# A change to a kernel

A Trainium2 kernel in Tile for eight cores. Each change is traced through the code before it is run; then its result is given, and at the end why.

## The inputs

From the reference program:

~~~python
D_MODEL = 1024
BATCH = 1
SEQ = 256
DEPTH = 2
CHUNK = 64
Q_BLOCK = 128
ROPE_BASE = 10000.0
EPS = 1e-6
MLA_HEADS = 8
MLA_NOPE = 64
MLA_ROPE = 32
MLA_V = 64
MLA_Q_LORA = 256
MLA_KV_LORA = 128
FOX_HEADS = 8
FOX_DIM = 64
RET_HEADS = 4
RET_QK = 256
RET_V = 512
N_GROUPS = 4
EXPERTS_PER_GROUP = 8
N_EXPERTS = N_GROUPS * EXPERTS_PER_GROUP
TOP_K = 2
D_EXPERT = 512
MOE_BLOCK = 128
N_EVEN = (DEPTH + 1) // 2
N_ODD = DEPTH // 2
EVEN_IN = MLA_Q_LORA + MLA_KV_LORA + MLA_ROPE + 3 * FOX_HEADS * FOX_DIM + FOX_HEADS
EVEN_MIX = MLA_HEADS * MLA_V + FOX_HEADS * FOX_DIM
ODD_IN = 2 * RET_HEADS * RET_QK + 2 * RET_HEADS * RET_V
ODD_MIX = RET_HEADS * RET_V
kernel_name = 'hybrid_mla_fox_retention_hmoe'
_drawn_inputs = setup_float32
def setup_float32(seed: int = 0) -> dict:
    key = jax.random.key(0)
    ks = jax.random.split(key, 24)
    nrm = lambda k, shape, fan_in: jax.random.normal(k, shape, jnp.float32) * (fan_in ** -0.5)
    gain = lambda k, shape: 1.0 + 0.02 * jax.random.normal(k, shape, jnp.float32)
    return {
        'x': jax.random.normal(ks[0], (BATCH, SEQ, D_MODEL), jnp.float32),
        'ln_mix_e': gain(ks[1], (N_EVEN, D_MODEL)),
        'w_in_e': nrm(ks[2], (N_EVEN, D_MODEL, EVEN_IN), D_MODEL),
        'ln_q_e': gain(ks[3], (N_EVEN, MLA_Q_LORA)),
        'w_uq_e': nrm(ks[4], (N_EVEN, MLA_Q_LORA, MLA_HEADS * (MLA_NOPE + MLA_ROPE)), MLA_Q_LORA),
        'ln_kv_e': gain(ks[5], (N_EVEN, MLA_KV_LORA)),
        'w_ukv_e': nrm(ks[6], (N_EVEN, MLA_KV_LORA, MLA_HEADS * (MLA_NOPE + MLA_V)), MLA_KV_LORA),
        'b_f_e': 3.0 + 0.5 * jax.random.normal(ks[7], (N_EVEN, FOX_HEADS), jnp.float32),
        'w_out_e': nrm(ks[8], (N_EVEN, EVEN_MIX, D_MODEL), EVEN_MIX),
        'ln_mix_o': gain(ks[9], (N_ODD, D_MODEL)),
        'w_in_o': nrm(ks[10], (N_ODD, D_MODEL, ODD_IN), D_MODEL),
        'w_out_o': nrm(ks[11], (N_ODD, ODD_MIX, D_MODEL), ODD_MIX),
        'ln_ffn': gain(ks[12], (DEPTH, D_MODEL)),
        'w_rg': nrm(ks[13], (DEPTH, D_MODEL, N_GROUPS), D_MODEL),
        'b_rg': 0.01 * jax.random.normal(ks[14], (DEPTH, N_GROUPS), jnp.float32),
        'w_re': nrm(ks[15], (DEPTH, D_MODEL, N_EXPERTS), D_MODEL),
        'b_re': 0.01 * jax.random.normal(ks[16], (DEPTH, N_EXPERTS), jnp.float32),
        'w_gate': nrm(ks[17], (DEPTH, N_EXPERTS, D_MODEL, D_EXPERT), D_MODEL),
        'w_up': nrm(ks[18], (DEPTH, N_EXPERTS, D_MODEL, D_EXPERT), D_MODEL),
        'w_down': nrm(ks[19], (DEPTH, N_EXPERTS, D_EXPERT, D_MODEL), D_EXPERT),
        'ln_f': gain(ks[20], (D_MODEL,)),
    }
def setup_float32(seed=0):
    import zlib
    import numpy as np
    out = dict(_drawn_inputs(seed))
    spreads = {}
    factors = {'ln_q_e': 3.503, 'ln_f': 8.715, 'b_rg': 3.245, 'b_re': 3.544}
    for name, (base, spread) in spreads.items():
        noise = np.random.default_rng([zlib.crc32(name.encode()), seed]).standard_normal(out[name].shape)
        drawn = base * np.exp(spread * noise) if base else spread * noise
        out[name] = __import__('jax').numpy.asarray(drawn.astype(out[name].dtype))
    for name, factor in factors.items():
        out[name] = (out[name] * factor).astype(out[name].dtype)
    return out
def setup_inputs():
    return {k: jnp.asarray(v).astype(jnp.bfloat16) for k, v in setup_float32(0).items()}
~~~

## The kernel

This version passes the check below. Parts that the changes do not touch are left out, as marked.

~~~python
import numpy as np
import concourse.bass as bass
from concourse import mybir
BF = mybir.dt.bfloat16
F32 = mybir.dt.float32
I32 = mybir.dt.int32
ALU = mybir.AluOpType
ACT = mybir.ActivationFunctionType
AX = mybir.AxisListType
GROUPS = [list(range(8))]
EPS = 1e-6
NEG = -1e30
C = 32
LIMIT = C
DEPTH = 4
def input_shard_spec():
    e = (None, ("core_a", "core_b", "hbm"), None, None)
    return {"w_gate": e, "w_up": e, "w_down": e}
def _const_tables():
    p = np.arange(128)
    f = {}
    f["ident"] = np.eye(128)
    f["upper"] = (p[:, None] < p[None, :]).astype(np.float32)
    f["chunkmask"] = np.where((p[None, :] // 64) <= (p[:, None] // 64), 0.0, NEG)
    f["causal"] = np.where(p[None, :] <= p[:, None], 0.0, NEG)
    f["stackI"] = (p[:, None] % 16 == p[None, :]).astype(np.float32)
    f["pair"] = ((p[:, None] % 16 == p[None, :] % 16) & (p[:, None] // 32 == p[None, :] // 32)).astype(np.float32)
    pos = np.arange(256, dtype=np.float32)
    inv = 10000.0 ** (-np.arange(16, dtype=np.float32) / 16)
    ang = (pos[None, :] * inv[:, None]).astype(np.float32)
    co, si = np.tile(np.cos(ang), (2, 1)), np.tile(np.sin(ang), (2, 1))
    sc = 96.0 ** -0.5
    mla = np.stack([np.concatenate([co, co]) * sc, np.concatenate([si, si]) * sc, np.concatenate([co, si])], axis=1)
    inv = 10000.0 ** (-np.arange(128, dtype=np.float32) / 128)
    ang = (pos[None, :] * inv[:, None]).astype(np.float32)
    ret = np.stack([np.cos(ang), np.sin(ang)], axis=1)
    i = np.arange(256)
    dec = np.zeros((4, 128, 384), np.float32)
    for h in range(4):
        lg = np.log(1.0 - 2.0 ** (-5.0 - h))
        d = i[None, :] - p[:, None]
        m = np.where(d >= 0, np.exp(np.maximum(d, 0) * lg), 0.0) * (256 ** -0.5)
        dec[h, :, 0:256] = m
        dec[h, :, 256:384] = m[:, 0:128]
    return f, mla.astype(np.float32), ret.astype(np.float32), dec
BF_NAMES = ["ident", "upper", "chunkmask", "causal", "stackI", "pair"]
def kernel(tc, ins, outs):
    nc = tc.nc
    tabs, mla, ret, dec = _const_tables()
    np_bf = mybir.dt.np(BF) if hasattr(mybir.dt, "np") else __import__("ml_dtypes").bfloat16
    bf_blob = nc.inline_tensor(np.concatenate([tabs[n] for n in BF_NAMES], axis=1).astype(np_bf), name="bf_blob")
    mla_blob = nc.inline_tensor(mla, name="mla_blob")
    ret_blob = nc.inline_tensor(ret, name="ret_blob")
    dec_blob = nc.inline_tensor(dec, name="dec_blob")
    pid = nc.sync.partition_id()
    pid_v = nc.vector.partition_id()
    ld = nc.sync.dma_start
    with (
        tc.sbuf_pool(name="sb", bufs=1) as sb,
        tc.sbuf_pool(name="wp", bufs=4) as wp,
        tc.psum_pool(name="pp", bufs=8) as pp,
    ):
        TAGS = {
            "xin": "m0", "wq1": "m0", "xg": "m1", "wk1": "m1", "xgl": "m2", "sqj": "m4", "wv1": "m2", "wc": "m3", "wg1": "m3",
            "hv": "m4", "ag1": "m5", "Ys": "m5", "XT": "m4", "wqkv": "m6", "wo1": "m6",
            "c32": "hallt", "hall": "hallt", "cn": "m4", "X2": "m4", "Ys2": "m5", "sg2": "f0", "P2": "f1", "Pw2": "f2", "hid2": "f3", "PwT2": "h3", "mlat": "rettm", "rett": "rettm", "rs": "rsd", "decay": "rsd", "x_own": "xofb", "fb": "xofb", "dgf": "hsd", "hsend": "hsd",
            "sg0": "wf64", "sg1": "wkp", "hh0": "wuq2", "ml": "f0", "xf0": "f0", "xf1": "f1", "xf2": "f2", "xf3": "f3", "tCq": "f0", "qa": "f1", "tSq": "f1", "kc": "f2", "tCk": "f2", "sq2": "f3", "tSk": "f3", "fall": "m4",
            "roq": "g0", "k32": "g0", "q32": "g1", "rok": "g1", "z": "g2", "og": "g2", "za": "g3", "sqo": "g3",
            "cum": "g4", "v1": "g4", "onef": "g5", "ST": "g5", "fin": "g6", "hf32": "g6",
            "wout": "h0", "sgl": "h0", "P0": "h1", "P1": "h2", "PT0": "h3", "PT1": "h4",
        }
        def T(shape, dt, name):
            return sb.tile(shape, dt, name=name, tag=TAGS.get(name, name))
        def bank(dt=F32):
            return pp.tile([128, 512] if dt == F32 else [128, 1024], dt, name="bank", tag="bank")
        xin = T([128, 2, 1024], BF, "xin")
        x_v = ins["x"][0].rearrange("(t p) d -> p t d", p=128)
        identt = T([128, 128], BF, "identt")
        lnT = T([128, 43], BF, "lnT")
        bfc = T([128, 5, 128], BF, "bfc")
        w_in = ins["w_in_e"][0].rearrange("(p k) n -> p k n", k=8)
        wc = T([128, 8, 416], BF, "wc")
# ... lines 83 to 86 left out
        bfb = T([66, 1], BF, "bfb")
        mlat = T([128, 3, 256], F32, "mlat")
        wout = T([128, 1024], BF, "wout")
        x_own = T([32, 1024], BF, "x_own")
        wrg = T([128, 2, 8, 4], BF, "wrg")
        wre = T([128, 2, 8, 32], BF, "wre")
        br = T([1, 2, 36], BF, "br")
        ld2 = nc.scalar.dma_start
        ld(out=xin[:, 0, :], in_=x_v[:, 0, :])
        ld2(out=identt[:], in_=bf_blob[:, 0:128])
        ld(out=xin[:, 1, :], in_=x_v[:, 1, :])
        ld2(out=lnT[:, 0:8], in_=ins["ln_mix_e"][0].rearrange("(p k) -> p k", k=8))
        ld2(out=wf8[:], in_=w_in[:, :, 1952:1960])
        ld(out=wc[:, 0:4, :], in_=w_in[:, 0:4, 0:416])
        ld(out=wc[:, 4:8, :], in_=w_in[:, 4:8, 0:416])
        for j in (1, 0, 2):
            ld(out=wqkv[:, :, j, :], in_=w_in[:, :, bass.ds(pid * 64 + (416 + 512 * j), 64)])
        ld2(out=lnT[:, 40:42], in_=ins["ln_q_e"][0].rearrange("(m p) -> p m", p=128))
        ld2(out=lnT[:, 42:43], in_=ins["ln_kv_e"][0].rearrange("(m p) -> p m", p=128))
        ident = identt[:]
        upper, cmask, causal = (bfc[:, i, :] for i in range(3))
        stackI = bfc[:, 3, 0:16]
        pairm = bfc[:, 4, :]
        bulk_log = []
        def after(d, name):
            tc.add_manual_dep(d.ins, name, mybir.DependencyInfo(mybir.DependencyClass.Sync, mybir.DependencyReason.DATA),
                              reason="order of the bulk loads")
        small = []
        def bulk(out, in_, gate=None):
            d = ld(out=out, in_=in_)
            if len(bulk_log) >= DEPTH:
                after(d, bulk_log[-DEPTH].ins.name)
            if gate is not None:
                after(d, gate.ins.name)
            bulk_log.append(d)
            for o, i in small[:2]:
                ld(out=o, in_=i)
            del small[:2]
        def load_in(t, src, gate=None):
            v = src.rearrange("(p k) n -> p k n", k=8)
            for j in range(4):
                bulk(t[:, 2 * j:2 * j + 2, :], v[:, 2 * j:2 * j + 2, :], gate)
        def load_g(l, e, gate=None):
            wg = wp.tile([128, 8, 512], BF, name="wg", tag="wg", bufs=5)
            load_in(wg, ins["w_gate"][l, e], gate)
            return wg
        def load_u(l, e, gate=None):
            wu = wp.tile([128, 8, 512], BF, name="wu", tag="wu")
            load_in(wu, ins["w_up"][l, e], gate)
            return wu
        def load_gu(l, e, gate=None):
            return load_g(l, e, gate), load_u(l, e, gate)
        def load_dn(l, e, gate=None):
            wd = wp.tile([128, 4, 1024], BF, name="wd", tag="wd")
            v = ins["w_down"][l, e].rearrange("(k p) n -> p k n", p=128)
            for j in range(4):
                bulk(wd[:, j, :], v[:, j, :], gate)
            return wd
        sm = lambda out, in_: small.append((out, in_))
        sm(out=wuq[:], in_=ins["w_uq_e"][0].rearrange("(k p) n -> p k n", p=128)[:, :, bass.ds(pid * 96, 96)])
        sm(out=wukv[:], in_=ins["w_ukv_e"][0][:, bass.ds(pid * 128, 128)])
        for j in range(2):
            sm(out=bfb[j:j + 1, :], in_=ins["b_f_e"][0:1, bass.ds(pid, 1)])
        sm(out=mlat[64:128, :, :], in_=mla_blob[:, :, :])
        sm(out=bfc[:], in_=bf_blob[:, 128:768].rearrange("p (n c) -> p n c", c=128))
        for j in range(2):
            sm(out=wout[64 * j:64 * j + 64, :], in_=ins["w_out_e"][0][bass.ds(pid * 64 + 512 * j, 64), :])
        for a in range(2):
            sm(out=x_own[16 * a:16 * a + 16, :], in_=ins["x"][0][bass.ds(pid * 16 + 128 * a, 16), :])
        sm(out=lnT[:, 16:32].rearrange("p (l k) -> p l k", l=2), in_=ins["ln_ffn"].rearrange("l (p k) -> p l k", k=8))
        sm(out=wre[:], in_=ins["w_re"].rearrange("l (p k) n -> p l k n", k=8))
        sm(out=wrg[:], in_=ins["w_rg"].rearrange("l (p k) n -> p l k n", k=8))
        sm(out=br[:, :, 0:4], in_=ins["b_rg"].rearrange("l (o n) -> o l n", o=1))
        sm(out=br[:, :, 4:36], in_=ins["b_re"].rearrange("l (o n) -> o l n", o=1))
        sm(out=lnT[:, 8:16], in_=ins["ln_mix_o"][0].rearrange("(p k) -> p k", k=8))
        sm(out=lnT[:, 32:40], in_=ins["ln_f"].rearrange("(p k) -> p k", k=8))
        gu0 = [load_gu(0, e) for e in range(4)]
        assert not small
        order = mybir.DependencyInfo(mybir.DependencyClass.NoSync, mybir.DependencyReason.DATA)
        act_state = {"set": None, "last": None}
        def act(out, in_, func, **kw):
            d = nc.scalar.activation(out, in_, func, **kw)
            tc.add_manual_dep(d.ins, act_state["set"].name, order, reason="table set")
            act_state["last"] = d
            return d
        def act_set(i):
            ins_ = mybir.InstLoadActFuncSet(act_func_set_id=i, name=nc.get_next_instruction_name(),
                                            engine=mybir.EngineType.Activation)
            nc.scalar.add_instruction(ins_)
            if act_state["last"] is not None:
                tc.add_manual_dep(ins_, act_state["last"].ins.name, order, reason="table set")
            act_state["set"] = ins_
# ... lines 179 to 181 left out
        ones = T([128, 128], BF, "ones")
        nc.gpsimd.memset(ones[:], 1.0)
        negones = T([66, 128], BF, "negones")
        nc.gpsimd.memset(negones[:], -1.0)
# ... lines 186 to 189 left out
        nm = T([66, 1], F32, "nm")
        nc.vector.tensor_scalar(nm[0:2, :], ident[0:2, 0:1], 1.0, None, op0=ALU.subtract)
        iota = T([128, 256], F32, "iota")
        nc.gpsimd.iota(iota[:], [[1, 256]], base=-1000, channel_multiplier=0, allow_small_or_imprecise_dtypes=True)
        onesf = T([128, 128], F32, "onesf")
        nc.gpsimd.memset(onesf[:], 1.0)
        identf = T([128, 128], F32, "identf")
        nc.gpsimd.tensor_copy(identf[:], ident)
        lnF = T([128, 43], F32, "lnF")
        wkp = T([128, 8, 64], BF, "wkp")
        nc.gpsimd.tensor_copy(wkp[:, :, 0:32], wc[:, :, 384:416])
        nc.gpsimd.tensor_scalar(wkp[:, :, 32:48], wc[:, :, 400:416], -1.0, None, op0=ALU.mult)
        nc.gpsimd.tensor_copy(wkp[:, :, 48:64], wc[:, :, 384:400])
        wf64 = T([128, 8, 64], BF, "wf64")
        nc.gpsimd.memset(wf64[:], 0.0)
        for j in range(2):
            nc.vector.tensor_copy(wf64[:, :, j:j + 1], wf8[:, :, bass.ds(pid_v, 1)])
        bfp = T([66, 1], F32, "bfp")
        nc.gpsimd.tensor_copy(bfp[0:2, :], bfb[0:2, :])
# ... lines 209 to 211 left out
        nc.gpsimd.tensor_copy(wuq2[:, 0, :, 96:128], wuq[:, :, 64:96])
        for o in (64, 96):
            nc.gpsimd.tensor_scalar(wuq2[:, 1, :, o:o + 16], wuq[:, :, 80:96], -1.0, None, op0=ALU.mult)
            nc.gpsimd.tensor_copy(wuq2[:, 1, :, o + 16:o + 32], wuq[:, :, 64:80])
        nc.gpsimd.memset(mlat[0:64, 0, :], 96.0 ** -0.5)
        nc.gpsimd.memset(mlat[0:64, 1, :], 0.0)
        wr = T([128, 2, 8, 36], F32, "wr")
        nc.gpsimd.tensor_copy(wr[:, :, :, 0:4], wrg[:])
        nc.gpsimd.tensor_copy(wr[:, :, :, 4:36], wre[:])
        def rsqrt(out, in_, scale=1.0):
            act(out, in_, ACT.Ln, bias=eps_t[0:out.shape[0], :], scale=scale)
            act(out, out, ACT.Exp, scale=-0.5)
        mm = nc.tensor.matmul
        pw = bank()
        for _ in range(22):
            mm(pw[:, 0:128], ones[:], ones[:], start=True, stop=True)
        xgh = T([128, 8, 256], BF, "xg")
        xgl = T([128, 8, 256], BF, "xgl")
# ... lines 230 to 234 left out
        for j in range(2):
            for tt in range(2):
                pt = bank(BF)
                for k in range(4):
                    nc.tensor.transpose(pt[:, k * 128:(k + 1) * 128],
                                        xin[:, tt, :].rearrange("p (q k) -> p k q", k=8)[:, 4 * j + k, :], ident)
                xf = T([128, 4, 128], F32, "xf%d" % (2 * tt + j))
                sl = (slice(None), slice(4 * j, 4 * j + 4), slice(tt * 128, (tt + 1) * 128))
                nc.vector.tensor_tensor(xf[:], pt[:, 0:512].rearrange("p (k t) -> p k t", k=4),
                                        lnT[:, 4 * j:4 * j + 4].unsqueeze(2).to_broadcast([128, 4, 128]), op=ALU.mult)
                nc.scalar.copy(xgh[sl], xf[:])
                xfs.append((sl, xf))
        for _ in range(12):
            mm(pw[:, 0:128], ones[:], ones[:], start=True, stop=True)
        for sl, xf in xfs:
            nc.vector.tensor_tensor(xgl[sl], xf[:], xgh[sl], op=ALU.subtract)
        for tt in range(2):
            nc.scalar.activation(sqj[:], xin[:, tt, :], ACT.Square, scale=1.0 / 32, accum_out=ms[:, tt:tt + 1])
        rsqrt(rsc[:], ms[:])
        nc.vector.tensor_scalar(ec[:], ms[:], EPS, EPS, op0=ALU.add, op1=ALU.mult)
        dgf = T([128, 2, 2, 128], F32, "dgf")
        for tt in range(2):
            nc.vector.tensor_scalar(dgf[:, 0, tt, :], identf[:], rsc[:, tt:tt + 1], None, op0=ALU.mult)
            nc.vector.tensor_scalar(dgf[:, 1, tt, :], identf[:], ec[:, tt:tt + 1], None, op0=ALU.mult)
        xhl = (xgh, xgl)
        pkv = bank()
# ... lines 261 to 268 left out
        for j in range(2):
            for tt in range(2):
                mm(prow[:, j * 256 + tt * 128:j * 256 + (tt + 1) * 128], onesf[:], dgf[:, j, tt, :], start=True, stop=True)
        rs = T([128, 512], F32, "rs")
        nc.vector.tensor_copy(rs[:], prow[:])
        epsx = rs[:, 256:512]
        sq2 = T([128, 3, 256], BF, "sq2")
        ones256 = T([128, 128], BF, "ones256")
        nc.gpsimd.memset(ones256[:], 1.0 / 256)
        ones128 = T([128, 128], BF, "ones128")
        nc.gpsimd.memset(ones128[:], 1.0 / 128)
        nc.gpsimd.tensor_copy(lnF[:, 40:43], lnT[:, 40:43])
        ml = T([128, 2, 256], F32, "ml")
        c32 = T([128, 3, 256], F32, "c32")
        cn = T([128, 2, 3, 256], BF, "cn")
        kc = T([128, 256], F32, "kc")
        nc.gpsimd.tensor_tensor(kc[64:128, :], mlat[64:128, 2, :], rs[64:128, 0:256], op=ALU.mult)
        for m in range(2):
            nc.scalar.activation(sq2[:, m, :], pqs[m][:, 0:256], ACT.Square)
        nc.scalar.activation(sq2[:, 2, :], pkv[:, 0:256], ACT.Square)
        pY = bank()
        def mm_Y(i):
            for k in range(8):
                for j, w in enumerate((wf64, wkp)):
                    mm(pY[64 * j:64 * j + 64, 0:256], w[:, k, :], xhl[i][:, k, :], start=i == 0 and k == 0, stop=i == 1 and k == 7,
                       skip_group_check=True)
# ... lines 295 to 311 left out
        nc.scalar.activation(zb, zz, ACT.Abs, bias=bfp[0:2, :])
        act(zb, zb, ACT.Exp, scale=-1.0)
        act(zb, zb, ACT.Ln, bias=1.0)
        for n, (j, src, mi) in enumerate(((2, pkv, 1), (0, pqs[0], 0), (1, pqs[1], 0))):
# ... lines 316 to 377 left out
        for a, (qk, vv, mask) in enumerate(kinds):
# ... lines 379 to 387 left out
            P = T([128, 384], BF, "P%d" % a)
# ... lines 389 to 400 left out
        for a, (qk, vv, mask) in enumerate(kinds):
            P, dgs = soft[a]
            pT = bank()
            PT = T([128, 384], BF, "PT%d" % a)
            r0 = 64 * (1 - a)
            for qt in range(2):
                for kt in range(qt + 1):
                    c0 = offq[qt] + kt * 128
                    mm(pT[:, c0:c0 + 128], P[:, c0:c0 + 128], dgs[qt][:], start=True, stop=True)
                c0, c1 = offq[qt], offq[qt] + 128 * (qt + 1)
                (nc.vector.tensor_copy if qt == 0 else nc.scalar.copy)(PT[:, c0:c1], pT[:, c0:c1])
            for qt in range(2):
                for kt in range(qt + 1):
                    c0 = offq[qt] + kt * 128
                    mm(po[r0:r0 + 64, qt * 128:(qt + 1) * 128], vv[:, kt, :], PT[:, c0:c0 + 128], start=kt == 0, stop=kt == qt)
                nc.vector.tensor_copy(mixT[r0:r0 + 64, qt * 128:(qt + 1) * 128],
                                                                      po[r0:r0 + 64, qt * 128:(qt + 1) * 128])
        head = pid // 2
        half = pid % 2
        wino = ins["w_in_o"][0].rearrange("(p k) n -> p k n", k=8)
        wino_l = {}
        def load_wino(name, off, gate):
            wino_l[name] = T([128, 8, 256], BF, name)
            for j in range(2):
                bulk(wino_l[name][:, 4 * j:4 * j + 4, :], wino[:, 4 * j:4 * j + 4, off], gate)
            return wino_l[name]
        ysend = T([128, 2, 1026], BF, "ysend")
        yrecv = T([128, 2, 1026], BF, "yrecv")
        def evac_y(banks, add=False):
            for i, (tt, n, pb) in enumerate(banks):
                dst = ysend[:, tt, 0:1024].rearrange("p (k q) -> p k q", k=8)[:, :, 64 * n:64 * n + 64]
                src = pb[:].rearrange("p (q k) -> p k q", k=8)
                if add:
                    nc.vector.tensor_tensor(dst, src, dst, op=ALU.add)
                elif i % 2 == 0:
                    nc.vector.tensor_copy(dst, src)
                else:
                    nc.scalar.copy(dst, src)
        trig = []
        def exchange(w):
            with tc.collective(replica_groups=GROUPS, shared_outs=[yrecv[:]], sems=2) as cc:
                r, snt = cc.sems
                inc = cc.remote_dma_broadcast_einops(
                    yrecv[:, :, 0:w], ysend[:, :, 0:w], remote_sem=r, local_sem=snt, rearrange="R (S t) a f -> S (R t) a f")
                trig.append(cc.last_trigger)
                cc.wait_inc(snt, nc.gpsimd.remote_dma_broadcast_local_sem_inc, acquire_for_writing=[ysend[:]], block_collective=True)
                cc.wait_inc(r, inc, acquire=[yrecv[:]])
        def reduce_y(fold):
            pr = bank()
            for k in range(8):
                for a in range(2):
                    mm(pr[:, k * 32 + 16 * a:k * 32 + 16 * a + 16], yrecv[:, a, k * 128:(k + 1) * 128], fold[a],
                       start=True, stop=True, skip_group_check=True)
            return pr
        def warm(n, lhsT, rhs):
            pj = bank()
            for _ in range(n):
                mm(pj[0:lhsT.shape[-1], 0:rhs.shape[-1]], lhsT, rhs, start=True, stop=True)
        def allgather(buf, src, **pat):
            with tc.collective(replica_groups=GROUPS, shared_outs=[buf[:]], sems=2) as cc:
                r, snt = cc.sems
                inc = cc.remote_dma_broadcast_einops(buf[:], src, remote_sem=r, local_sem=snt, **pat)
                trig.append(cc.last_trigger)
                cc.wait_inc(snt, nc.gpsimd.remote_dma_broadcast_local_sem_inc, acquire_for_writing=[src], block_collective=True)
                cc.wait_inc(r, inc, acquire=[buf[:]])
        nsq = T([128, 8, 32], BF, "nsq")
        xgn = T([128, 8, 32], F32, "xgn")
        rsn = T([128, 32], F32, "rsn")
        hf32 = T([128, 8, 32], F32, "hf32")
        plain_fold = (stackI, stackI)
        def add_residual(fold=plain_fold):
            pr = reduce_y(fold)
            nc.vector.tensor_tensor(xres[:], pr[:, 0:256].rearrange("p (k t) -> p k t", k=8), xres[:], op=ALU.add)
        def norm_own(g0, out):
            nc.scalar.activation(nsq[:], xres[:], ACT.Square)
            nc.vector.tensor_tensor(xgn[:], xres[:], lnT[:, g0:g0 + 8].unsqueeze(2).to_broadcast([128, 8, 32]), op=ALU.mult)
            pn = bank()
            for k in range(8):
                mm(pn[:, 0:32], ones1k[:], nsq[:, k, :], start=k == 0, stop=k == 7)
            rsqrt(rsn[:], pn[:, 0:32])
            nc.vector.tensor_tensor(out, xgn[:], rsn[:].unsqueeze(1).to_broadcast([128, 8, 32]), op=ALU.mult)
        xgb = T([128, 8, 32], BF, "xgb")
        hsend = T([32, 1056], BF, "hsend")
        hall = T([128, 2, 1056], BF, "hall")
        hsend_w = bfc[:].rearrange("p n c -> p (n c)")[:, 0:512]
        brb = T([32, 2, 36], F32, "brb")
        pbr = bank()
        mm(pbr[0:32, 0:72], ones[0:1, 0:32], br[:].rearrange("p l n -> p (l n)"), start=True, stop=True)
        nc.vector.tensor_copy(brb[:].rearrange("p l n -> p (l n)"), pbr[0:32, 0:72])
        def moe(l, gu, dn, after_ag):
            g0 = 16 + 8 * l
            lnb = lnT[:, g0:g0 + 8].unsqueeze(2).to_broadcast([128, 8, 32])
            nc.vector.tensor_tensor(xgn[:], xres[:], lnb, op=ALU.mult)
            nc.scalar.activation(nsq[:], xres[:], ACT.Square)
            nc.gpsimd.tensor_tensor(xgb[:], xres[:], lnb, op=ALU.mult)
            pn = bank()
# ... lines 497 to 502 left out
            for k in range(8):
                nc.tensor.transpose(ph[0:32, k * 128:(k + 1) * 128], xgb[:, k, :], ident)
            warm(5, hsend_w[:, 0:128], hsend_w[:])
            L = T([32, 36], F32, "L")
# ... lines 507 to 518 left out
            nc.vector.tensor_scalar(pen[:], L[:, 0:4], s8[:, 0:1], 0.0, op0=ALU.add, op1=ALU.is_lt)
            nc.vector.scalar_tensor_tensor(em[:], pen[:].unsqueeze(2).to_broadcast([32, 4, 8]), NEG,
                                           L[:, 4:36].rearrange("p (g e) -> p g e", g=4), op0=ALU.mult, op1=ALU.add)
            emf = em[:].rearrange("p g e -> p (g e)")
            nc.vector.tensor_reduce(s8[:, 2:3], emf, axis=AX.X, op=ALU.max, negate=True)
            nc.vector.max(m8[:], emf)
            nc.vector.reciprocal(s8[:, 4:5], s8[:, 1:2])
            nc.vector.tensor_scalar(hsend[:, 512:1024], ph[0:32, 512:1024], rq, None, op0=ALU.mult)
            act(ee[:], emf, ACT.Exp, bias=s8[:, 2:3])
            nc.vector.scalar_tensor_tensor(ee[:], emf, m8[:, 1:2], ee[:], op0=ALU.is_ge, op1=ALU.mult, accum_out=s8[:, 3:4])
            nc.vector.reciprocal(s8[:, 5:6], s8[:, 3:4])
            nc.vector.tensor_scalar(hsend[:, 1024:1056], ee[:], s8[:, 5:6], s8[:, 4:5], op0=ALU.mult, op1=ALU.mult)
            act_set(18)
            allgather(hall, hsend[:], repeat="R (a t) f -> S (R t) a f", sizes=dict(a=2))
            after_ag()
            warm(9, hsend[:, 1024:1056], hsend[:, 0:512])
            gates = hall[:, :, bass.ds(pid_v * 4 + 1024, 4)]
            s01 = T([128, 8], BF, "s01")
            nc.vector.tensor_scalar(s01[:].rearrange("p (a e) -> p a e", a=2), gates, 0.0, None, op0=ALU.is_gt)
            pp_ = bank()
            mm(pp_[:, 0:4], upper, s01[:, 0:4], start=True, stop=True)
            mm(pp_[:, 4:8], upper, s01[:, 4:8], start=True, stop=False)
            mm(pp_[:, 4:8], ones[:], s01[:, 0:4], start=False, stop=True)
            mm(pp_[:, 8:12], ones[:], s01[:, 0:4], start=True, stop=False)
            mm(pp_[:, 8:12], ones[:], s01[:, 4:8], start=False, stop=True)
            warm(2, hsend[:, 1024:1056], hsend[:, 0:512])
            posm = T([128, 8], F32, "posm")
            nc.vector.scalar_tensor_tensor(posm[:], s01[:], -1000.0, pp_[:, 0:8], op0=ALU.mult, op1=ALU.add)
            wn = T([128, 8], F32, "wn")
            sj = T([1, 1], F32, "sj")
            cnt = T([1, 1], I32, "cnt")
            def moe_round(rd):
                P = T([128, 8, C], BF, "Pm")
                nc.vector.tensor_tensor(P[:], iota[:, rd * C:(rd + 1) * C].unsqueeze(1).to_broadcast([128, 8, C]),
                                        posm[:].unsqueeze(2).to_broadcast([128, 8, C]), op=ALU.is_equal)
                if rd == 0:
                    nc.vector.tensor_copy(wn[:].rearrange("p (a e) -> p a e", a=2), gates)
                    nc.vector.tensor_reduce(cnt[:], pp_[0:1, 8:12], axis=AX.X, op=ALU.max)
                Pw = T([128, 8, C], BF, "Pw")
                nc.gpsimd.tensor_tensor(Pw[:], P[:], wn[:].unsqueeze(2).to_broadcast([128, 8, C]), op=ALU.mult)
                XT = T([128, 8, 128], BF, "XT")
                for b in range(2):
# ... lines 561 to 584 left out
                nc.vector.tensor_copy(PwT[:], pt[:, 0:256])
                def hid_T(h, hh):
                    ptb = bank(BF)
                    for m in range(2):
                        nc.tensor.transpose(ptb[:, m * 128:(m + 1) * 128], hh[:, m * 128:(m + 1) * 128], ident)
                    nc.vector.tensor_copy(hid[:, 2 * h:2 * h + 2, :], ptb[:, 0:256].rearrange("p (m c) -> p m c", m=2))
# ... lines 591 to 621 left out
                evac_y(pys, add=rd > 0)
            def wide_round(s0):
                n2 = 96
                for e in range(4):
# ... lines 626 to 650 left out
                    nc.scalar.activation(sg2[:], pg[:, 0:4 * n2], ACT.Silu)
                    hid2 = T([128, 4, n2], BF, "hid2")
                    nc.vector.tensor_tensor(hid2[:].rearrange("p m c -> p (m c)"), sg2[:], pu[:, 0:4 * n2], op=ALU.mult)
                    Ys2 = T([96, 1024], BF, "Ys2")
                    for n in range(2):
                        py = bank()
                        for m in range(4):
                            mm(py[0:n2, :], hid2[:, m, :], dn[e][:, m, n * 512:(n + 1) * 512], start=m == 0, stop=m == 3)
                        nc.vector.tensor_copy(Ys2[:, n * 512:(n + 1) * 512], py[0:n2, :])
                    for n in range(2):
                        for tt in range(2):
                            pb = bank()
                            mm(pb[:], PwT2[:, tt * 128:(tt + 1) * 128], Ys2[:, n * 512:(n + 1) * 512], start=True, stop=True)
                            evac_y([(tt, n, pb)], add=True)
            moe_round(0)
            rv = nc.values_load(cnt[0:1, 0:1], min_val=0, max_val=256,
                                skip_runtime_bounds_check_because="a count of at most 256 tokens")
            with tc.If(rv > LIMIT):
                moe_round(1)
                with tc.If(rv > 2 * LIMIT):
                    for s0 in (64, 160):
                        wide_round(s0)
            act_state["last"] = nc.scalar.copy(sj[:], ysend[0:1, 1, 0:1])
            act_set(6)
            exchange(1024)
        yb = []
        for tt in range(2):
            for n in range(2):
                pb = bank()
                mm(pb[:], mixT[:, tt * 128:(tt + 1) * 128], wout[:, n * 512:(n + 1) * 512], start=True, stop=True)
                yb.append((tt, n, pb))
        evac_y(yb)
        exchange(1024)
        t0 = trig[-1]
        warm(5, ysend[:, 1, 896:1024], ysend[:, 1, 0:512])
        dn0 = [load_dn(0, e, t0) for e in range(3)]
        add_residual()
        def rest1():
            t1 = trig[-1]
            dn0.append(load_dn(0, 3, t1))
            load_wino("wq1", bass.ds(head * 256, 256), t1)
            load_wino("wk1", bass.ds(head * 256 + 1024, 256), t1)
            load_wino("wv1", bass.ds(pid * 256 + 2048, 256), t1)
            load_wino("wg1", bass.ds(pid * 256 + 4096, 256), t1)
            for j in range(2):
                bulk(wo1[:, j, :], ins["w_out_o"][0][bass.ds(pid * 256 + 128 * j, 128), :], t1)
            bulk(rett[:], ret_blob[:, :, :], t1)
            bulk(decay[:], dec_blob[bass.ds(head, 1), :, :].rearrange("a p n -> p (a n)"), t1)
            gate1.append(load_g(1, 0, t1))
        gate1 = []
        wo1 = T([128, 2, 1024], BF, "wo1")
        rett = T([128, 2, 256], F32, "rett")
        cosr, sinr = rett[:, 0, :], rett[:, 1, :]
        decay = T([128, 384], F32, "decay")
        moe(0, gu0, dn0, rest1)
        wq1, wk1, wv1, wg1 = (wino_l[n] for n in ("wq1", "wk1", "wv1", "wg1"))
        up1 = [load_u(1, 0, trig[-1])]
        add_residual()
        h1 = T([128, 8, 32], BF, "h1")
        norm_own(8, h1[:])
        act_set(18)
# ... lines 712 to 716 left out
        gate1.append(load_g(1, 3, trig[-1]))
        warm(8, h1[:, 7, :], wq1[:, 0:2, :].rearrange("p k n -> p (k n)"))
        hv = T([128, 8, 256], BF, "hv")
        agv = ag1[:].rearrange("p r (k a t) -> p k a r t", k=8, a=2)
# ... lines 721 to 748 left out
        ST = T([128, 384], BF, "ST")
# ... lines 750 to 799 left out
        add_residual((fold1[:, 0, :], fold1[:, 1, :]))
        def rest3():
            for e in range(1, 4):
                dn1.append(load_dn(1, e, trig[-1]))
# ... lines 804 to 807 left out
        fb = T([32, 1024], BF, "fb")
# ... lines 809 to 823 left out
~~~

## The check

Each version is built for the chip and then run in the instruction-level simulator with its race detector on. The run must end, and the outputs must be finite and agree with the reference within bounds. A version can fail by a data race, a semaphore race, a deadlock, NaN or inf, wrong values, a read of memory that it has not written, or a refusal by the build. The simulator fills memory that was never written with NaN and refuses most reads of bytes that still belong to an earlier tile. Tile gives a tile its slot at its first write; tiles of one tag take their slots in the order in which the code first writes them, while other ready work may be reordered; a deadlock over slots is found when the kernel is built.

## Change 1, to the kernel above

~~~diff
--- before.py
+++ after.py
@@ -17,41 +17,30 @@
     e = (None, ("core_a", "core_b", "hbm"), None, None)
     return {"w_gate": e, "w_up": e, "w_down": e}
 def _const_tables():
-    p = np.arange(128)
-    f = {}
-    f["ident"] = np.eye(128)
-    f["upper"] = (p[:, None] < p[None, :]).astype(np.float32)
-    f["chunkmask"] = np.where((p[None, :] // 64) <= (p[:, None] // 64), 0.0, NEG)
-    f["causal"] = np.where(p[None, :] <= p[:, None], 0.0, NEG)
-    f["stackI"] = (p[:, None] % 16 == p[None, :]).astype(np.float32)
-    f["pair"] = ((p[:, None] % 16 == p[None, :] % 16) & (p[:, None] // 32 == p[None, :] // 32)).astype(np.float32)
     pos = np.arange(256, dtype=np.float32)
     inv = 10000.0 ** (-np.arange(16, dtype=np.float32) / 16)
     ang = (pos[None, :] * inv[:, None]).astype(np.float32)
-    co, si = np.tile(np.cos(ang), (2, 1)), np.tile(np.sin(ang), (2, 1))
-    sc = 96.0 ** -0.5
-    mla = np.stack([np.concatenate([co, co]) * sc, np.concatenate([si, si]) * sc, np.concatenate([co, si])], axis=1)
+    mla = np.concatenate([np.cos(ang), np.sin(ang)], axis=0)
     inv = 10000.0 ** (-np.arange(128, dtype=np.float32) / 128)
-    ang = (pos[None, :] * inv[:, None]).astype(np.float32)
+    ang = (pos[None, 0:128] * inv[:, None]).astype(np.float32)
     ret = np.stack([np.cos(ang), np.sin(ang)], axis=1)
-    i = np.arange(256)
-    dec = np.zeros((4, 128, 384), np.float32)
+    per = np.zeros((128, 4, 4), np.float32)
+    p = np.arange(128, dtype=np.float64)
     for h in range(4):
         lg = np.log(1.0 - 2.0 ** (-5.0 - h))
-        d = i[None, :] - p[:, None]
-        m = np.where(d >= 0, np.exp(np.maximum(d, 0) * lg), 0.0) * (256 ** -0.5)
-        dec[h, :, 0:256] = m
-        dec[h, :, 256:384] = m[:, 0:128]
-    return f, mla.astype(np.float32), ret.astype(np.float32), dec
-BF_NAMES = ["ident", "upper", "chunkmask", "causal", "stackI", "pair"]
+        per[:, h, 0] = lg
+        per[:, h, 1] = lg * (1000 - p) - np.log(16.0)
+        per[:, h, 2] = np.cos((128 * inv).astype(np.float32))
+        per[:, h, 3] = np.sin((128 * inv).astype(np.float32))
+    return np.eye(128), mla.astype(np.float32), ret.astype(np.float32), per
 def kernel(tc, ins, outs):
     nc = tc.nc
-    tabs, mla, ret, dec = _const_tables()
+    eye, mla, ret, per = _const_tables()
     np_bf = mybir.dt.np(BF) if hasattr(mybir.dt, "np") else __import__("ml_dtypes").bfloat16
-    bf_blob = nc.inline_tensor(np.concatenate([tabs[n] for n in BF_NAMES], axis=1).astype(np_bf), name="bf_blob")
+    eye_blob = nc.inline_tensor(eye.astype(np_bf), name="eye_blob")
     mla_blob = nc.inline_tensor(mla, name="mla_blob")
     ret_blob = nc.inline_tensor(ret, name="ret_blob")
-    dec_blob = nc.inline_tensor(dec, name="dec_blob")
+    per_blob = nc.inline_tensor(per, name="per_blob")
     pid = nc.sync.partition_id()
     pid_v = nc.vector.partition_id()
     ld = nc.sync.dma_start
@@ -63,7 +52,7 @@
         TAGS = {
             "xin": "m0", "wq1": "m0", "xg": "m1", "wk1": "m1", "xgl": "m2", "sqj": "m4", "wv1": "m2", "wc": "m3", "wg1": "m3",
             "hv": "m4", "ag1": "m5", "Ys": "m5", "XT": "m4", "wqkv": "m6", "wo1": "m6",
-            "c32": "hallt", "hall": "hallt", "cn": "m4", "X2": "m4", "Ys2": "m5", "sg2": "f0", "P2": "f1", "Pw2": "f2", "hid2": "f3", "PwT2": "h3", "mlat": "rettm", "rett": "rettm", "rs": "rsd", "decay": "rsd", "x_own": "xofb", "fb": "xofb", "dgf": "hsd", "hsend": "hsd",
+            "c32": "hallt", "hall": "hallt", "cn": "m4", "X2": "m4", "Ys2": "m5", "sg2": "f0", "P2": "f1", "Pw2": "f2", "hid2": "f3", "PwT2": "h3", "mlat": "rettm", "rett": "rettm", "rs": "rsd", "decay": "rsd", "cs": "xofb", "R": "m4", "rt": "wkp", "x_own": "xofb", "fb": "xofb", "dgf": "hsd", "hsend": "hsd",
             "sg0": "wf64", "sg1": "wkp", "hh0": "wuq2", "ml": "f0", "xf0": "f0", "xf1": "f1", "xf2": "f2", "xf3": "f3", "tCq": "f0", "qa": "f1", "tSq": "f1", "kc": "f2", "tCk": "f2", "sq2": "f3", "tSk": "f3", "fall": "m4",
             "roq": "g0", "k32": "g0", "q32": "g1", "rok": "g1", "z": "g2", "og": "g2", "za": "g3", "sqo": "g3",
             "cum": "g4", "v1": "g4", "onef": "g5", "ST": "g5", "fin": "g6", "hf32": "g6",
@@ -92,8 +81,11 @@
         wre = T([128, 2, 8, 32], BF, "wre")
         br = T([1, 2, 36], BF, "br")
         ld2 = nc.scalar.dma_start
+        head = pid // 2
         ld(out=xin[:, 0, :], in_=x_v[:, 0, :])
-        ld2(out=identt[:], in_=bf_blob[:, 0:128])
+        ld2(out=identt[:], in_=eye_blob[:, :])
+        cs = T([32, 256], F32, "cs")
+        ld2(out=cs[:], in_=mla_blob[:, :])
         ld(out=xin[:, 1, :], in_=x_v[:, 1, :])
         ld2(out=lnT[:, 0:8], in_=ins["ln_mix_e"][0].rearrange("(p k) -> p k", k=8))
         ld2(out=wf8[:], in_=w_in[:, :, 1952:1960])
@@ -105,8 +97,8 @@
         ld2(out=lnT[:, 42:43], in_=ins["ln_kv_e"][0].rearrange("(m p) -> p m", p=128))
         ident = identt[:]
         upper, cmask, causal = (bfc[:, i, :] for i in range(3))
-        stackI = bfc[:, 3, 0:16]
-        pairm = bfc[:, 4, :]
+        stackI = bfc[:, 4, 0:16]
+        pairm = bfc[:, 3, :]
         bulk_log = []
         def after(d, name):
             tc.add_manual_dep(d.ins, name, mybir.DependencyInfo(mybir.DependencyClass.Sync, mybir.DependencyReason.DATA),
@@ -147,8 +139,8 @@
         sm(out=wukv[:], in_=ins["w_ukv_e"][0][:, bass.ds(pid * 128, 128)])
         for j in range(2):
             sm(out=bfb[j:j + 1, :], in_=ins["b_f_e"][0:1, bass.ds(pid, 1)])
-        sm(out=mlat[64:128, :, :], in_=mla_blob[:, :, :])
-        sm(out=bfc[:], in_=bf_blob[:, 128:768].rearrange("p (n c) -> p n c", c=128))
+        per_t = T([128, 4], F32, "per_t")
+        sm(out=per_t[:], in_=per_blob[:, bass.ds(head, 1), :].rearrange("p h f -> p (h f)"))
         for j in range(2):
             sm(out=wout[64 * j:64 * j + 64, :], in_=ins["w_out_e"][0][bass.ds(pid * 64 + 512 * j, 64), :])
         for a in range(2):
@@ -195,6 +187,11 @@
         nc.gpsimd.memset(onesf[:], 1.0)
         identf = T([128, 128], F32, "identf")
         nc.gpsimd.tensor_copy(identf[:], ident)
+        R = T([32, 3, 128], F32, "R")
+        nc.gpsimd.memset(R[:], 0.0)
+        for j, c0, c1, src, g in ((0, 64, 128, 0, 96.0 ** -0.5), (1, 64, 128, 16, 96.0 ** -0.5), (2, 64, 96, 0, 1.0), (2, 96, 128, 16, 1.0)):
+            nc.gpsimd.tensor_scalar(R[:, j, c0:c1].rearrange("p (r t) -> p r t", t=16),
+                                    identf[0:32, src:src + 16].unsqueeze(1).to_broadcast([32, (c1 - c0) // 16, 16]), g, None, op0=ALU.mult)
         lnF = T([128, 43], F32, "lnF")
         wkp = T([128, 8, 64], BF, "wkp")
         nc.gpsimd.tensor_copy(wkp[:, :, 0:32], wc[:, :, 384:416])
@@ -215,6 +212,16 @@
             nc.gpsimd.tensor_copy(wuq2[:, 1, :, o + 16:o + 32], wuq[:, :, 64:80])
         nc.gpsimd.memset(mlat[0:64, 0, :], 96.0 ** -0.5)
         nc.gpsimd.memset(mlat[0:64, 1, :], 0.0)
+        nc.vector.tensor_reduce(stackI, ident.rearrange("p (r t) -> p t r", t=16), axis=AX.X, op=ALU.max)
+        nc.gpsimd.memset(causal, 0.0)
+        nc.gpsimd.affine_select(causal, causal, [[-1, 128]], ALU.is_ge, NEG, base=0, channel_multiplier=1)
+        nc.gpsimd.memset(cmask, 0.0)
+        nc.gpsimd.memset(bfc[0:64, 1, 64:128], NEG)
+        nc.gpsimd.affine_select(upper, ones[:], [[1, 128]], ALU.is_gt, 0.0, base=0, channel_multiplier=-1)
+        iv = ident.rearrange("p (a b t) -> p a b t", b=2, t=16)
+        pv = pairm.rearrange("p (a b t) -> p a b t", b=2, t=16)
+        for j in range(2):
+            nc.gpsimd.tensor_tensor(pv[:, :, j, :], iv[:, :, j, :], iv[:, :, 1 - j, :], op=ALU.add)
         wr = T([128, 2, 8, 36], F32, "wr")
         nc.gpsimd.tensor_copy(wr[:, :, :, 0:4], wrg[:])
         nc.gpsimd.tensor_copy(wr[:, :, :, 4:36], wre[:])
@@ -246,6 +253,9 @@
                 xfs.append((sl, xf))
         for _ in range(12):
             mm(pw[:, 0:128], ones[:], ones[:], start=True, stop=True)
+        pmt = [bank(), bank()]
+        for j in range(3):
+            mm(pmt[j // 2][:, (j % 2) * 256:(j % 2) * 256 + 256], R[:, j, :], cs[:], start=True, stop=True)
         for sl, xf in xfs:
             nc.vector.tensor_tensor(xgl[sl], xf[:], xgh[sl], op=ALU.subtract)
         for tt in range(2):
@@ -282,6 +292,8 @@
         c32 = T([128, 3, 256], F32, "c32")
         cn = T([128, 2, 3, 256], BF, "cn")
         kc = T([128, 256], F32, "kc")
+        nc.scalar.copy(mlat[64:128, 0:2, :], pmt[0][64:128, :].rearrange("p (j t) -> p j t", j=2))
+        nc.scalar.copy(mlat[64:128, 2, :], pmt[1][64:128, 0:256])
         nc.gpsimd.tensor_tensor(kc[64:128, :], mlat[64:128, 2, :], rs[64:128, 0:256], op=ALU.mult)
         for m in range(2):
             nc.scalar.activation(sq2[:, m, :], pqs[m][:, 0:256], ACT.Square)
@@ -415,8 +427,6 @@
                     mm(po[r0:r0 + 64, qt * 128:(qt + 1) * 128], vv[:, kt, :], PT[:, c0:c0 + 128], start=kt == 0, stop=kt == qt)
                 nc.vector.tensor_copy(mixT[r0:r0 + 64, qt * 128:(qt + 1) * 128],
                                                                       po[r0:r0 + 64, qt * 128:(qt + 1) * 128])
-        head = pid // 2
-        half = pid % 2
         wino = ins["w_in_o"][0].rearrange("(p k) n -> p k n", k=8)
         wino_l = {}
         def load_wino(name, off, gate):
@@ -487,7 +497,7 @@
         pbr = bank()
         mm(pbr[0:32, 0:72], ones[0:1, 0:32], br[:].rearrange("p l n -> p (l n)"), start=True, stop=True)
         nc.vector.tensor_copy(brb[:].rearrange("p l n -> p (l n)"), pbr[0:32, 0:72])
-        def moe(l, gu, dn, after_ag):
+        def moe(l, gu, dn, after_ag, between=lambda: None):
             g0 = 16 + 8 * l
             lnb = lnT[:, g0:g0 + 8].unsqueeze(2).to_broadcast([128, 8, 32])
             nc.vector.tensor_tensor(xgn[:], xres[:], lnb, op=ALU.mult)
@@ -531,7 +541,7 @@
             act_set(18)
             allgather(hall, hsend[:], repeat="R (a t) f -> S (R t) a f", sizes=dict(a=2))
             after_ag()
-            warm(9, hsend[:, 1024:1056], hsend[:, 0:512])
+            warm(11, hsend_w[:, 0:128], hsend_w[:])
             gates = hall[:, :, bass.ds(pid_v * 4 + 1024, 4)]
             s01 = T([128, 8], BF, "s01")
             nc.vector.tensor_scalar(s01[:].rearrange("p (a e) -> p a e", a=2), gates, 0.0, None, op0=ALU.is_gt)
@@ -541,7 +551,7 @@
             mm(pp_[:, 4:8], ones[:], s01[:, 0:4], start=False, stop=True)
             mm(pp_[:, 8:12], ones[:], s01[:, 0:4], start=True, stop=False)
             mm(pp_[:, 8:12], ones[:], s01[:, 4:8], start=False, stop=True)
-            warm(2, hsend[:, 1024:1056], hsend[:, 0:512])
+            warm(3, hsend_w[:, 0:128], hsend_w[:])
             posm = T([128, 8], F32, "posm")
             nc.vector.scalar_tensor_tensor(posm[:], s01[:], -1000.0, pp_[:, 0:8], op0=ALU.mult, op1=ALU.add)
             wn = T([128, 8], F32, "wn")
@@ -663,6 +673,7 @@
                             mm(pb[:], PwT2[:, tt * 128:(tt + 1) * 128], Ys2[:, n * 512:(n + 1) * 512], start=True, stop=True)
                             evac_y([(tt, n, pb)], add=True)
             moe_round(0)
+            between()
             rv = nc.values_load(cnt[0:1, 0:1], min_val=0, max_val=256,
                                 skip_runtime_bounds_check_because="a count of at most 256 tokens")
             with tc.If(rv > LIMIT):
@@ -673,6 +684,9 @@
             act_state["last"] = nc.scalar.copy(sj[:], ysend[0:1, 1, 0:1])
             act_set(6)
             exchange(1024)
+        rett = T([128, 2, 256], F32, "rett")
+        cosr, sinr = rett[:, 0, :], rett[:, 1, :]
+        decay = T([128, 384], F32, "decay")
         yb = []
         for tt in range(2):
             for n in range(2):
@@ -684,6 +698,10 @@
         t0 = trig[-1]
         warm(5, ysend[:, 1, 896:1024], ysend[:, 1, 0:512])
         dn0 = [load_dn(0, e, t0) for e in range(3)]
+        bulk(rett[:, :, 0:128], ret_blob[:, :, :], t0)
+        act(decay[:, 0:256], iota[:], ACT.Exp, scale=per_t[:, 0:1], bias=per_t[:, 1:2])
+        nc.gpsimd.affine_select(decay[:, 0:256], decay[:, 0:256], [[1, 256]], ALU.is_ge, 0.0, base=0, channel_multiplier=-1)
+        nc.gpsimd.tensor_copy(decay[:, 256:384], decay[:, 0:128])
         add_residual()
         def rest1():
             t1 = trig[-1]
@@ -694,15 +712,17 @@
             load_wino("wg1", bass.ds(pid * 256 + 4096, 256), t1)
             for j in range(2):
                 bulk(wo1[:, j, :], ins["w_out_o"][0][bass.ds(pid * 256 + 128 * j, 128), :], t1)
-            bulk(rett[:], ret_blob[:, :, :], t1)
-            bulk(decay[:], dec_blob[bass.ds(head, 1), :, :].rearrange("a p n -> p (a n)"), t1)
             gate1.append(load_g(1, 0, t1))
         gate1 = []
         wo1 = T([128, 2, 1024], BF, "wo1")
-        rett = T([128, 2, 256], F32, "rett")
-        cosr, sinr = rett[:, 0, :], rett[:, 1, :]
-        decay = T([128, 384], F32, "decay")
-        moe(0, gu0, dn0, rest1)
+        def extend_rett():
+            pt_ = nc.gpsimd
+            rt = T([128, 2, 128], F32, "rt")
+            for j, (a, b, op) in enumerate(((0, 1, ALU.subtract), (1, 0, ALU.add))):
+                pt_.tensor_scalar(rett[:, j, 128:256], rett[:, a, 0:128], per_t[:, 2:3], None, op0=ALU.mult)
+                pt_.tensor_scalar(rt[:, j, :], rett[:, b, 0:128], per_t[:, 3:4], None, op0=ALU.mult)
+                pt_.tensor_tensor(rett[:, j, 128:256], rett[:, j, 128:256], rt[:, j, :], op=op)
+        moe(0, gu0, dn0, rest1, extend_rett)
         wq1, wk1, wv1, wg1 = (wino_l[n] for n in ("wq1", "wk1", "wv1", "wg1"))
         up1 = [load_u(1, 0, trig[-1])]
         add_residual()
~~~

### Trace

1. The diff in order.
- Tables: `mla` becomes [32,256], `ret` [128,2,128], `per` is a new [128,4,4]. The mask tables and `dec` go, and `eye_blob` replaces `bf_blob`.
- `TAGS`: `cs` joins "xofb", `R` joins "m4", `rt` joins "wkp".
- `head` moves up, `half` goes, and `cs` is loaded on the scalar queue.
- `stackI` and `pairm` swap planes of `bfc`. The small loads of `mlat` and `bfc` go, and `per_t` comes.
- GpSimd builds `R`. VectorE and GpSimd build the five planes of `bfc`.
- `pmt` takes two PSUM banks and three matmuls, and two scalar copies fill `mlat`.
- `moe` gains `between`, and two warms read `hsend_w`.
- `rett` gets a half load and `extend_rett`. `decay` is computed on chip.

2. Do the planes of `bfc` hold the old values?
- Upper: `affine_select(upper, ones[:], [[1, 128]], ALU.is_gt, 0.0, ... channel_multiplier=-1)` keeps 1 where c - p > 0, which is p < c.
- Causal: p - c >= 0 keeps 0, else NEG, as before.
- Chunk mask: `bfc[0:64, 1, 64:128]` is exactly p//64=0, c//64=1, and plane 1 is `cmask`.
- `pairm`: column 32a+16j+t gets ident at that column plus ident at 32a+16(1-j)+t, so it is 1 where p//32=a and p%16=t. For p=37 (a=1, t=5) columns 37 and 53 are set. This matches.
- `stackI`: the max over r of ident[p,16r+t] is 1 where p%16=t. The result is 0 or 1, exact in bf16, and a max accumulates no sum.

The values agree.

3. Is any unwritten part of `bfc` read? Only columns 0:16 of plane 4 are written. `hsend_w` takes `[:, 0:512]`, planes 0 to 3, and all four are written over 128 columns. Under the old numbering plane 3 would have been the partial one, and the swap of `stackI` to plane 4 avoids this. The printed uses of `stackI` stay within 0:16. The warms use `hsend_w[:, 0:128]` as weights and 512 moving columns, one bank of fp32. Closed by the two new index lines.

4. Does `mlat` get the same contents? `R[:, 0, 64:128]` is four copies of a 16-wide identity from rows 0:16, scaled by 96^-0.5, so output partition 64+16r+t holds cos row t scaled. Plane 1 uses src=16: `identf[0:32, 16:32]` selects rows 16+t, the sines. Plane 2 puts cos at 64:96 and sin at 96:128. The old table had `[co, co]*sc`, `[si, si]*sc`, `[co, si]`, the same 64 rows. The zero fill of `R` comes first, so all 128 output partitions are finite. Operands are fp32 with K=32 and N=256. Bank `pmt[0]` holds two finished groups; the second start clears bits and not data, by the Trainium skill's page on PSUM, and neither group continues. ScalarE reads PSUM legally, and GpSimd touches only SBUF `mlat` afterwards. The copies precede `kc` in code, so the first read finds data.

5. Can the bank pool lock? Code order takes `pw`, four `pt`, two `pmt` and one later bank: eight. The next banks reuse `pw` and the `pt` slots, whose readers (`xf`) are earlier. `pmt` is released by scalar copies that need only those matmuls and the `mlat` slot. The known banks then live are two `pmt`, `pkv`, two `pqs`, `prow` and `pY`: seven. Lines 261 to 268 are left out; the printed names fit.

6. Can tag "xofb" lock the sync queue? `cs` is first written by the scalar queue, and `x_own` must wait for the three `pmt` matmuls. Its load sits in code among the gate and up loads; were that order kept, later loads would wait too. What do the matmuls need? `cs` (scalar queue), `R` (GpSimd, from `identf`, from `identt`), and the PE work before them: transposes of `xin` and `ident`, whose loads come before the small list. The xf multiplies need `lnT[:, 0:8]`, on the scalar queue. GpSimd writes `R` before `wkp`, `bfp`, `wuq2` and `wr`; only `wr` needs loads behind `x_own`, and it comes after `R`. VectorE's earlier work needs `wf8` and `ident`. No edge returns to a load behind `x_own`.

7. Tag "m4": `R` is written first, then `sqj`, then `cn`. `sqj` waits for the `pmt` matmuls, which precede it in code and do not need it. No cycle. Tag "wkp": `rt` is 2·128·4 = 1024 bytes, as is `wkp` (8·64·2). `rt` comes after `moe_round(0)`, and a later `sg1` in the `If` waits for three-op GpSimd chains that need only `rett` and `per_t`. moe_round is partly left out; `sg1` carries this tag by `TAGS`. Growth of space is one tile of 16 bytes per partition plus padding.

8. Is `decay` right? `iota` holds i-1000. Scale lg and bias lg(1000-p) - ln 16 give exp(lg(i-p))/16, and 1/16 is 256^-0.5. At h=0, p=127, i=0 the exponent is about 4.03 - 2.77, finite, then zeroed by i-p >= 0. At p=0, i=255 it is about -8.1 - 2.77. Intermediate terms near 32 cost about 2e-6 in fp32, negligible. Columns 256:384 copy 0:128. ScalarE accepts per-partition scale and bias, by the Trainium skill's ScalarE page.

9. Is the table set right for that Exp? `act` ties it after the current set, which served Ln and Exp in attention as far as the printed lines show. `act_set(18)` is tied only to the last `act`, so does this Exp stay before it? Its inputs `iota`, `per_t` and the slot of `rs` are ready before the exchange, while `act_set(18)` follows the routing Exp that needs the received data. A slip is remote, though not excluded by an edge.

10. `rett`: the load fills 0:128 of both planes. `extend_rett` j=0 gives cos·cos b - sin·sin b; j=1 gives sin·cos b + cos·sin b, with b = 128·inv in per columns 2 and 3. The two multiplies read 0:128, and 128:256 is written and read back only in plane j, so j=0 does not disturb j=1. Each Q7 core stays on its own partitions. The load precedes in code; `mlat`, the earlier "rettm" tile, has its printed readers in attention.

11. Small items. The small list goes from 17 entries to 16, and 32 bulk loads drain two each, so `assert not small` holds. `half` has no printed reader; left-out lines cannot be judged. `head` is defined before `per_t`. `moe(1)` uses the empty default of `between`.

12. Weighing: no printed line fails. The riskiest new access is `x_own` in the slot of `cs`, closed by `R` and `cs` depending only on loads ahead of it. Residual doubt lies in builder checks of the new GpSimd forms, the removed `half`, and the table-set edge. The forecast is that the version will pass.

Verdict before the run: it passes the check (chance of passing: 82 in 100).

### Result

The version passed the check.

## Why change 1 passed

A near version read memory that it had not written, or went out of bounds:

~~~text
concourse.bass_interp.WorkerFailure: Worker process crashed during simulation: 1 (exit code 1), 2 (exit code 1), 3 (exit code 1), 4 (exit code 1), 5 (exit code 1), 6 (exit code 1), 7 (exit code 1), 8 (exit code 1)
Worker 1 raised RuntimeError: Attempt to read data for sbuf tensor bfc_110 (id: 9) accessed memory that's partially uninitialized
(The other workers' errors are in this exception's `raised`, and on stderr.)
~~~

From that version to this one:

~~~diff
--- before.py
+++ after.py
@@ -98,6 +98,6 @@
         ident = identt[:]
         upper, cmask, causal = (bfc[:, i, :] for i in range(3))
-        stackI = bfc[:, 3, 0:16]
-        pairm = bfc[:, 4, :]
+        stackI = bfc[:, 4, 0:16]
+        pairm = bfc[:, 3, :]
         bulk_log = []
         def after(d, name):
@@ -477,4 +477,5 @@
         xgn = T([128, 8, 32], F32, "xgn")
         rsn = T([128, 32], F32, "rsn")
+        hf32 = T([128, 8, 32], F32, "hf32")
         plain_fold = (stackI, stackI)
         def add_residual(fold=plain_fold):
~~~

The easiest place to break was `bfc`. Its constant load `sm(out=bfc[:], ...)` is gone, so only the bytes that the new VectorE and GpSimd lines write exist.

`stackI` is 16 columns wide. The other four planes are filled over all 128 columns: `upper`, `cmask` and `causal` in planes 0 to 2, and `pairm` through `pv`.

`hsend_w` flattens the planes and takes `[:, 0:512]`, that is planes 0 to 3. `warm(11, hsend_w[:, 0:128], hsend_w[:])` and its neighbours stream all 512 columns through the PE. With `pairm = bfc[:, 3, :]` and `stackI = bfc[:, 4, 0:16]` every one of them is written.

The near version had `stackI = bfc[:, 3, 0:16]`. Columns 400 to 511 of the flat view were then never written, which fits its message that a read of `bfc_110` met "partially uninitialized" memory. The message does not name the reading instruction; a warm over `hsend_w` is the likely one.

The rule comes from the check and that message: a matmul whose result is thrown away still reads its operands. The other differing line, the tile call for `hf32`, is not in the message.

The trace in hindsight. The forecast was right. Step 3 decided it: it counted planes 0 to 3 under `hsend_w` and saw that the plane swap moves the partial plane out of reach. The near version's message confirms that.

The recounts hold: 16 small entries instead of 17, 1024 bytes for `rt` and `wkp`, and exponents 4.03 - 2.77 and -8.1 - 2.77.

Step 5 rested on left-out lines for the banks, and steps 7 and 11 on left-out parts of `moe_round` and on unseen readers of `half`. The pass settles for the checker the new GpSimd forms, `half`, and the bank and slot orders in the schedule that was run. It adds no edge that holds the Exp of `decay` before `act_set(18)`.

To carry over. When a whole-tile load is replaced by piecewise on-chip writes, list every view of that tile, flattened warm-up operands included, and check that the written columns cover each view.
